# A change to a kernel

A Trainium2 kernel in raw Bass. Each change is traced through the code before it is run; then its result is given, and at the end why.

## The inputs

From the reference program:

~~~python
D_MODEL = 1024
BATCH = 1
SEQ = 512
DEPTH = 2
GRID_W = 64
CTX_LEN = 256
MLA_HEADS = 8
QK_NOPE = 64
QK_ROPE = 32
V_HEAD = 64
Q_LORA = 384
KV_LORA = 256
AXIS_ROPE = QK_ROPE // 2
ROPE_BASE = 10000.0
Q_BLOCK = 128
FNET_GROUPS = 4
FNET_GROUP_W = 64
FNET_W = FNET_GROUPS * FNET_GROUP_W
HYENA_W = 256
HYENA_CONV = 3
FILTER_EMB = 33
FILTER_ORDER = 64
DECAY_TARGET = 1e-2
FAST_DECAY_PCT = 0.3
SLOW_DECAY_PCT = 1.5
MLA_W = MLA_HEADS * V_HEAD
MIX_W = MLA_W + FNET_W + HYENA_W
OFF_Q = 0
OFF_KV = OFF_Q + Q_LORA
OFF_KR = OFF_KV + KV_LORA
OFF_F = OFF_KR + QK_ROPE
OFF_H = OFF_F + FNET_W
IN_W = OFF_H + 3 * HYENA_W
D_FF = 4 * D_MODEL
N_MOD = 6
EPS = 1e-6
N_MIXERS = 2
N_A_LAYERS = (DEPTH + 1) // 2
N_B_LAYERS = DEPTH // 2
HG_EXPAND = 128
HG_HEADS = D_MODEL // HG_EXPAND
HG_KDIM = HG_EXPAND
HG_VDIM = D_MODEL // HG_HEADS
HG_CHUNK = 32
ATT_HEAD_DIM = 128
ATT_HEADS = D_MODEL // ATT_HEAD_DIM
DILATED_GROUPS = ((128, 1), (512, 4), (2048, 16))
ROPE_THETA = 500000.0
def setup_inputs(seed=0):
    out = dict(first_inputs(seed))
    for name, value in second_inputs(seed + 1).items():
        if name != "x":
            out[name + "_2"] = value
    return out
def setup_inputs(seed=0):
    import zlib
    import numpy as np
    out = dict(_drawn_inputs(seed))
    spreads = {}
    factors = {'ctx': 3.389,
     'norm1_g': 2.864,
     'q_norm_g': 8.0,
     'kv_norm_g': 7.142,
     'hy_conv_b': 8.0,
     'hy_b1': 8.0,
     'hy_freq': 8.0,
     'hy_b2': 8.0}
    for name, (base, spread) in spreads.items():
        noise = np.random.default_rng([zlib.crc32(name.encode()), seed]).standard_normal(out[name].shape)
        drawn = base * np.exp(spread * noise) if base else spread * noise
        out[name] = jnp.asarray(drawn.astype(out[name].dtype))
    for name, factor in factors.items():
        out[name] = (out[name] * factor).astype(out[name].dtype)
    return out
~~~

## The kernel

This version passes the check below. Parts that the changes do not touch are left out, as marked.

~~~python
import itertools
import math
from contextlib import ExitStack, contextmanager
import numpy as np
import concourse.bass as bass
from concourse import mybir
F32 = mybir.dt.float32
F32R = mybir.dt.float32r
I32 = mybir.dt.int32
ALU = mybir.AluOpType
ACT = mybir.ActivationFunctionType
AX = mybir.AxisListType.X
P = 128
D = 1024
KD = D // P
LX, LC = 512, 256
T = LX + LC
X_COLS, C_COLS = (0, LX), (LX, T)
DEPTH = 2
# ... lines 20 to 47 left out
class Signal:
    def __init__(self, nc, name, step=1):
        self.sem = nc.alloc_semaphore(name)
        self.step, self.start, self.sent = step, 0, 0
        self.turn = None
    @property
    def one(self):
        self.sent += 1
        return self.sem, self.step
    def at(self, n):
        value = (self.start + n) * self.step
        return value if self.turn is None else value + self.turn[0] * (self.turn[1] * self.step)
    @property
    def up(self):
        return self.sem, self.step
# ... lines 63 to 65 left out
class Signals:
# ... lines 67 to 69 left out
        def signal(key, name, step=1):
# ... lines 71 to 91 left out
        self.landed = signal("landed", "tables_landed", 16)
# ... lines 93 to 115 left out
    def landing(self, name):
        return self.called(name, 16)
# ... lines 118 to 131 left out
        before = list(self.named)
# ... lines 133 to 141 left out
        before = {s: s.start for s in self.all()}
# ... lines 143 to 188 left out
        self.needs, self.after, self.weights_first = needs, after, weights_first
        self.square, self.wide, self.sums, self.by_pool, self.slow = square, None, None, False, False
# ... lines 191 to 196 left out
    for at in itertools.chain((BEFORE,), main):
# ... lines 198 to 214 left out
class Region:
    def __init__(self, S, M, slots, banks):
        self.S, self.M, self.slots, self.banks = S, M, slots, banks
        self.jobs, self.units, self.sides, self.taken = [], [], [], {}
        self.landed, self.loaded = [0] * RING, M.loaded
        M.loaded = 0
# ... lines 221 to 263 left out
    def freed(self, u):
        former = self.units[u].former
# ... lines 266 to 273 left out
    def wait_done(self, eng, j):
        done = self.S.by_act if j.engine == "act" else self.S.by_dve
        eng.wait_ge(done.sem, done.at(j.nth))
    def sync(self, sp):
        S, M = self.S, self.M
# ... lines 279 to 287 left out
        S, M = self.S, self.M
# ... lines 289 to 338 left out
        S = self.S
# ... lines 340 to 351 left out
        S = self.S
# ... lines 353 to 366 left out
    def gpsimd(self, pool):
        S, M = self.S, self.M
        for j in self.jobs:
            if j.by_pool:
                n = j.n
                for done, added, nth, dst, i in ((S.sq_act, S.sq_add, j.square_nth, j.square[1], 0),
                                                 (S["wide_act"], S["wide_add"], j.wide_nth, j.wide[1], 1)):
                    pool.wait_ge(done.sem, done.at(nth + 1))
                    pool.wait_ge(added.sem, added.at(nth))
                    pool.tensor_tensor(dst, dst, M.sq[:, i, 0:n], ALU.add).then_inc(*added.one)
# ... lines 377 to 380 left out
        S, M, unit = self.S, self.M, self.units[u]
        landed = S.weights[u % RING]
# ... lines 383 to 387 left out
        S, M = self.S, self.M
# ... lines 389 to 437 left out
        S, M, unit = self.S, self.M, self.units[u]
# ... lines 439 to 441 left out
    def vector(self, dve):
        S, M = self.S, self.M
# ... lines 444 to 449 left out
        for j in self.jobs:
# ... lines 451 to 462 left out
            if j.square and not j.by_pool:
# ... lines 464 to 467 left out
                else:
                    dve.tensor_tensor(dst, dst, M.sq[:, 0, 0:n], ALU.add).then_inc(*S.sq_add.one)
            if j.wide and not j.by_pool:
# ... lines 471 to 474 left out
                else:
                    dve.tensor_tensor(dst, dst, M.sq[:, 1, 0:n], ALU.add).then_inc(*S["wide_add"].one)
# ... lines 477 to 481 left out
        self.M.loaded = len(ahead)
# ... lines 483 to 505 left out
        self.S, self.M, self.src, self.a, self.b, self.width = R.S, R.M, src, a, b, width
# ... lines 507 to 516 left out
    def at(self, step):
        return self.start + min(self.lag + step, self.limit)
# ... lines 519 to 525 left out
        S, M, n = self.S, self.M, self.first
# ... lines 527 to 534 left out
        M, a, b = self.M, self.a, self.b
# ... lines 536 to 541 left out
        S = self.S
# ... lines 543 to 546 left out
    def high_parts(self, act, step, pace=0.5):
        S, a, b = self.S, self.a, self.b
# ... lines 549 to 562 left out
        S, a, b = self.S, self.a, self.b
# ... lines 564 to 568 left out
        S = self.S
# ... lines 570 to 573 left out
        S, a, b = self.S, self.a, self.b
# ... lines 575 to 600 left out
        S, M, n, a, b = self.S, self.M, self.first, self.a, self.b
        half = a // (b - a)
# ... lines 603 to 615 left out
        S, M, a, b = self.S, self.M, self.a, self.b
        n, half = self.first, a // (b - a)
# ... lines 618 to 633 left out
        S, M, a, b = self.S, self.M, self.a, self.b
        yield from super().vector(dve)
        yield self.at(8) + 1
        half = a // (b - a)
# ... lines 638 to 649 left out
class BorderThread(NormThread):
    SECOND_BANK = 6
    def __init__(self, R, y, last, *args):
        self.y, self.last, self.sums = y, last, R.n_sums
# ... lines 654 to 658 left out
    def tensor(self, pe):
        S, M, n, a, b = self.S, self.M, self.post, self.a, self.b
        yield self.start + 1.3
        pe.wait_ge(S["sums_added"].sem, S["sums_added"].at(self.sums))
# ... lines 663 to 674 left out
        S, M, n = self.S, self.M, self.post
# ... lines 676 to 688 left out
        S, M, n, a, b = self.S, self.M, self.post, self.a, self.b
# ... lines 690 to 701 left out
        S, M, n, a, b = self.S, self.M, self.post, self.a, self.b
# ... lines 703 to 710 left out
        S = self.S
# ... lines 712 to 714 left out
        S, n = self.S, self.post
# ... lines 716 to 734 left out
class LeaveThread(Thread):
    def __init__(self, R, B, dst, border, half, start):
        self.R, self.S, self.M, self.tok, self.dst, self.border, self.start = R, R.S, R.M, B.tokens, dst, border, start
        self.half = half
        self.items = [(2 * half + t, kh) for t in range(2) for kh in range(2)]
        self.banks = (0, 1, 2, 3) if half else (6,) * 4
        self.former = [R.taken[b] for b in self.banks] if half else []
# ... lines 742 to 749 left out
    def tensor(self, pe):
        S, M = self.S, self.M
        for i, ((t, kh), bank) in enumerate(zip(self.items, self.banks)):
# ... lines 753 to 755 left out
            if self.half:
                self.R.wait_done(pe, self.former[i])
# ... lines 758 to 763 left out
        S, M = self.S, self.M
# ... lines 765 to 778 left out
        S = self.S
# ... lines 780 to 789 left out
        self.S, self.blocks, self.split, self.lo, self.hi, self.start = R.S, blocks, split, lo, hi, start
# ... lines 791 to 802 left out
        S = self.S
# ... lines 804 to 808 left out
class SideThread(Thread):
    SUM_BANK = 6
    WIDE = 512
    def __init__(self, R, plan, sw, sa, start, pitch, gains, lag=2, free=()):
        self.S, self.M, self.plan, self.sw, self.sa = R.S, R.M, plan, sw, sa
        self.gains, self.lag, self.free = gains, lag, free
        self.times, self.done = [start], [0]
# ... lines 816 to 819 left out
    def at(self, u, k):
        return self.times[u] + (self.times[u + 1] - self.times[u]) * k / KD
# ... lines 822 to 825 left out
    def sync(self, sp):
        S, n = self.S, 4 * len(self.plan)
        for i in range(n):
            u, q = divmod(i, 4)
            former, r = divmod(i - 2, 4)
# ... lines 831 to 834 left out
            if i >= 2 and r == 3:
                sp.wait_ge(S.side_acc.sem, S.side_acc.at(former + 1))
            elif i >= 2:
                sp.wait_ge(S.side_step.sem, S.side_step.at(self.done[former] + (2 * r + 2) * self.plan[former][0].n))
# ... lines 839 to 841 left out
    def tensor(self, pe):
        S, M = self.S, self.M
        for u, (side, _) in enumerate(self.plan):
# ... lines 845 to 848 left out
            for c in range(side.n):
                sums = self.column(u, c)
# ... lines 851 to 856 left out
    def vector(self, dve):
        S, M = self.S, self.M
        for u, (side, _) in enumerate(self.plan):
            for k in range(KD):
# ... lines 861 to 867 left out
                for c in range(side.n):
                    col = M.cond[:, k, side.c0 + c:side.c0 + c + 1]
# ... lines 870 to 873 left out
                    else:
                        dve.wait_ge(S.side_step.sem, S.side_step.at(self.done[u] + (k - 1) * side.n + c + 1))
# ... lines 876 to 883 left out
        S, M, sides = self.side.S, self.side.M, self.side
# ... lines 885 to 907 left out
def norm(nc, S, M, src, kt, width, groups, out, scale, bias=None, split=None, k0=0, add=None, summed=None):
    lo, hi = groups[0][0], groups[-1][1]
    w = hi - lo
    sq, rs, tmp = M.sq, M.rs, M.tmp
    with S.stage(nc) as block:
        @block.scalar
        def _(act):
            for k in range(0, kt if summed is None else 0, 2):
                if k >= 2:
                    act.wait_ge(S.summed.sem, S.summed.at(k - 1))
                act.activation(sq[:, 0, 0:w], src(k, lo, hi), ACT.Square).then_inc(*S.sq_act.one)
# ... lines 919 to 939 left out
        def _(dve):
# ... lines 941 to 944 left out
            for k in range(1, kt if summed is None else 0, 2):
                if k >= 2:
                    dve.wait_ge(S.summed.sem, S.summed.at(k - 1))
                dve.tensor_tensor(sq[:, 1, 0:w], src(k, lo, hi), src(k, lo, hi), ALU.mult).then_inc(*S.sq_dve.one)
# ... lines 949 to 1027 left out
    with S.stage(nc, own=True) as block:
# ... lines 1029 to 1045 left out
        self.M, self.owner = M, {}
# ... lines 1047 to 1052 left out
        self.nc, self.S, self.M, self.io, self.l = nc, S, M, io, l
        self.banks = BankOwners(M)
        self.last = l == DEPTH - 1
# ... lines 1056 to 1078 left out
class FourierThread(Thread):
    def __init__(self, X, sb, lo, length, banks, t_in, t_ch, t_tok, before=None):
        self.X, self.lo, self.length, self.nt, self.banks = X, lo, length, length // P, banks
        self.t_in, self.t_ch, self.t_tok, self.before = t_in, t_ch, t_tok, before
# ... lines 1083 to 1086 left out
        self.landed = 1 + (before is not None)
    def sync(self, sp):
        X, S = self.X, self.X.S
        yield self.t_in
        if not self.before:
            sp.dma_start(X.chan[:, :], X.io["fnet_channels"]).then_inc(*S.landing("channels_landed").one)
        else:
            sp.wait_ge(S["fourier_acc"].sem, S["fourier_acc"].at(self.f0))
        sp.dma_start(self.tok[:, :, :, :], X.io[f"fnet_tokens_{self.length}"])\
            .then_inc(*S.landing("token_tables_landed").one)
    def tensor(self, pe):
        X, S, M, nt, lo = self.X, self.X.S, self.X.M, self.nt, self.lo
        yield self.t_ch
        if not self.before:
            pe.wait_ge(S.landing("channels_landed").sem, S.landing("channels_landed").at(1))
# ... lines 1102 to 1122 left out
        S, M = self.X.S, self.X.M
# ... lines 1124 to 1131 left out
        S, M = self.X.S, self.X.M
# ... lines 1133 to 1137 left out
class LatentThread(Thread):
    def __init__(self, X, t_kv, t_q):
        self.X, self.t_kv, self.t_q = X, t_kv, t_q
        groups = [X_COLS] if X.last else [X_COLS, C_COLS]
        M = X.M
        self.parts = [(3, 2, KV_LORA, [X_COLS, C_COLS], lambda i: M.f[:, i, :], (4, 5), M.rs[:, :], "kv_norm_g"),
                      (0, 3, Q_LORA, groups, lambda i: X.q_squares[:, i, :], (6, 7), M.sq[:, 0, :], "q_norm_g")]
    def scalar(self, act):
        X, S, M = self.X, self.X.S, self.X.M
# ... lines 1147 to 1162 left out
    def tensor(self, pe):
        X, S, M = self.X, self.X.S, self.X.M
        done = 0
        for part, (_, n, _, groups, squares, banks, _, _) in enumerate(self.parts):
# ... lines 1167 to 1169 left out
            for i in range(n):
                done += 1
                pe.wait_ge(S["latent_sq"].sem, S["latent_sq"].at(done))
                for bank, (a, b) in zip(banks, groups):
                    mm = pe.matmul(M.ps[:, bank, 0:b - a], M.ones[:, :], squares(i)[:, a:b], start=i == 0,
                                   stop=i == n - 1)
            mm.then_inc(*S["latent_sum"].one)
    def vector(self, dve):
        X, S, M = self.X, self.X.S, self.X.M
        for part, (k0, n, _, groups, _, _, rs, gain) in enumerate(self.parts):
# ... lines 1180 to 1182 left out
            for i in range(n):
                c = M.p[:, k0 + i, 0:w]
                dve.scalar_tensor_tensor(c, c, M.col(gain, X.l, i), rs[:, 0:w], ALU.mult, ALU.mult)\
                    .then_inc(*S["latent"].one)
class ValueThread(Thread):
    BANKS = (2, 3, 4, 5)
    def __init__(self, X, t_in, start):
        self.X, self.t_in, self.start = X, t_in, start
    def sync(self, sp):
        X, S = self.X, self.X.S
        yield self.t_in
        src = X.io["w_ukv"][X.l].rearrange("(k p) (h n) -> p k h n", p=P, n=P)
        sp.dma_start(X.wkv[:, :, :, :], src).then_inc(*S.landing("w_ukv_landed").one)
    def tensor(self, pe):
        X, S, M = self.X, self.X.S, self.X.M
        yield self.start
        landed = S.landing("w_ukv_landed")
# ... lines 1200 to 1209 left out
        X, S, M = self.X, self.X.S, self.X.M
# ... lines 1211 to 1214 left out
class KeyRopeThread(Thread):
    BANK = 6
    def __init__(self, X, t_in, start):
        self.X, self.t_in, self.start = X, t_in, start
    def sync(self, sp):
        X, S = self.X, self.X.S
        yield self.t_in
        landed = S.landing("rope_landed")
# ... lines 1223 to 1226 left out
    def tensor(self, pe):
        X, S, M = self.X, self.X.S, self.X.M
        yield self.start
        landed = S.landing("rope_landed")
# ... lines 1231 to 1234 left out
    def vector(self, dve):
        X, S, M = self.X, self.X.S, self.X.M
        yield self.start + 0.5
        r = slice(NOPE, QK)
        landed = S.landing("rope_landed")
# ... lines 1240 to 1249 left out
class HeadThread(Thread):
    def __init__(self, X, head, start, banks):
        self.X, self.head, self.start, self.banks = X, head, start, banks
        self.n_act = 3 if X.last else 4
        X.heads.append(self)
    def needs(self):
        S, h = self.X.S, self.head
        return [(S["head_kept"], self.n_act * (h + 1)), (S["head_roped"], h + 1)]
    def freed(self, eng):
        X = self.X
        if self.head >= 2:
            eng.wait_ge(X.S.scores.sem, X.S.scores.at(X.per_head * (self.head - 1)))
    def tensor(self, pe):
        X, S, M, h = self.X, self.X.S, self.X.M, self.head
        a, b, c = self.banks
        done = self.n_act * h
# ... lines 1266 to 1269 left out
        X.banks.claim(pe, a, (S["head_kept"], done + 1), (S["head_rope_part"], 2 * h + 2))
# ... lines 1271 to 1273 left out
        X.banks.claim(pe, b, (S["head_kept"], done + 2))
# ... lines 1275 to 1277 left out
        X.banks.claim(pe, c, (S["head_kept"], done + self.n_act))
# ... lines 1279 to 1281 left out
        if not X.last:
# ... lines 1283 to 1286 left out
    def scalar(self, act):
        X, S, M, h = self.X, self.X.S, self.X.M, self.head
# ... lines 1289 to 1302 left out
        if not X.last:
            act.activation(q[0:QK, LX:T], M.ps[0:QK, c, LC:2 * LC], ACT.Copy, scale=scale).then_inc(*kept.one)
    def vector(self, dve):
        X, S, M, h = self.X, self.X.S, self.X.M, self.head
# ... lines 1307 to 1323 left out
class QueryWeights(Thread):
    def __init__(self, X, t_in):
        self.X, self.t_in = X, t_in
    def sync(self, sp):
        X, S = self.X, self.X.S
        yield self.t_in
        for k in range(3):
            src = X.io["w_uq"][X.l][k * P:(k + 1) * P, :].rearrange("p (h n) -> p h n", n=QK)
            sp.dma_start(X.wq[:, k, :, 0:QK], src).then_inc(*S.landing("w_uq_landed").one)
    def gpsimd(self, pool):
        X, S = self.X, self.X.S
        yield self.t_in + 1
        landed = S.landing("w_uq_landed")
# ... lines 1337 to 1339 left out
        for half in range(2):
# ... lines 1341 to 1343 left out
class AttendThread(Thread):
    S_BANK, T_BANK, Y_BANK = 0, 3, 5
    def __init__(self, X, start, width):
        self.X, self.start, self.width = X, start, width
        self.units = []
        for h in range(HEADS):
            self.units += [(h, i * 2 * P, 0, T) for i in range(2)] + ([] if X.last else [(h, LX, LX, LC)])
    def at(self, u, inside):
        return self.start + u * self.width + inside
# ... lines 1353 to 1356 left out
        X, S, M, units = self.X, self.X.S, self.X.M, self.units
# ... lines 1358 to 1412 left out
    def scalar(self, act):
        X, S, M, units = self.X, self.X.S, self.X.M, self.units
        t_ps = X.flat[:, self.T_BANK * 512:self.T_BANK * 512 + T]
        def keep(u, i):
# ... lines 1417 to 1420 left out
            if i == 0 and u == 1:
                act.wait_ge(S["fourier_acc"].sem, S["fourier_acc"].at(2 if X.last else 4))
# ... lines 1423 to 1444 left out
    def vector(self, dve):
        X, S, M, units = self.X, self.X.S, self.X.M, self.units
# ... lines 1447 to 1460 left out
        def store(u):
# ... lines 1462 to 1464 left out
            if h >= 4 and u % X.per_head == 0 and h % 2 == 0:
                dve.wait_ge(S["hyena_out"].sem, S["hyena_out"].at(2 if X.last else 4))
# ... lines 1467 to 1480 left out
class HyenaThread(Thread):
    def __init__(self, X, sb, lo, length, t_in, t_conv, t_z, t_f, t_b, before=None):
        self.X, self.lo, self.length, self.nt, self.before = X, lo, length, length // P, before
# ... lines 1484 to 1491 left out
    def col(self, b):
        return self.X.M.p[:, 8 + b, self.lo:self.lo + self.length]
    def sync(self, sp):
        X, S = self.X, self.X.S
# ... lines 1496 to 1498 left out
        sp.dma_start(self.ta[:, :, :, :], X.io[f"hy_ta_{self.length}"]).then_inc(*S.landing("hyena_ta_landed").one)
        yield self.t_in[1]
        sp.wait_ge(S["fourier_acc"].sem, S["fourier_acc"].at(2 if X.last else 4))
        if self.before:
            sp.wait_ge(S["hyena_mixed"].sem, S["hyena_mixed"].at(self.f0))
        sp.dma_start(self.kf[:, :, :, :], X.filters[X.l, self.length]).then_inc(*S.landing("hyena_kf_landed").one)
    def tensor(self, pe):
        X, S, M, nt, length = self.X, self.X.S, self.X.M, self.nt, self.length
        yield self.t_z
        for b in range(2):
# ... lines 1509 to 1511 left out
            for t in range(nt):
                tr = pe.transpose(M.ps[:, bank, t * P:(t + 1) * P], self.col(4 + b)[:, t * P:(t + 1) * P],
                                  M.ident[:, :])
            tr.then_inc(*S["hyena_turned"].one)
        for f in range(nt):
            yield self.t_f[f]
            bank = 6 + f % 2
            if f == 0:
                landed = S.landing("hyena_ta_landed")
# ... lines 1521 to 1539 left out
        S, M = self.X.S, self.X.M
# ... lines 1541 to 1548 left out
    def convolve(self, dve, b):
        X, S, M, n = self.X, self.X.S, self.X.M, self.length
        w = lambda j: M.col("hy_conv_w", X.l, 6 * j + b)
        u, s = self.col(b), X.conv[:, b % 2, 0:n]
        step = S["conv_step"]
        chain(dve, step, dve.tensor_scalar(s, u, w(1), M.col("hy_conv_b", X.l, b), ALU.mult, ALU.add))
        chain(dve, step, dve.scalar_tensor_tensor(s[:, 1:n], u[:, 0:n - 1], w(0), s[:, 1:n], ALU.mult, ALU.add))
        chain(dve, step, dve.scalar_tensor_tensor(u[:, 0:n - 1], u[:, 1:n], w(2), s[:, 0:n - 1], ALU.mult, ALU.add))
        chain(dve, step, dve.tensor_copy(u[:, n - 1:n], s[:, n - 1:n]))
    def vector(self, dve):
        X, S, M = self.X, self.X.S, self.X.M
        m = X.m
        for n, b in enumerate((2, 4, 3, 5, 0, 1)):
            yield self.t_conv + n * self.length / 220
            self.convolve(dve, b)
            if b >= 4:
                dve.tensor_tensor(self.col(b), self.col(b - 2), self.col(b), ALU.mult).then_inc(*S["hyena_z"].one)
        for f in range(self.nt):
            yield self.t_f[f] + 3.5
            if f == 0:
                landed = S.landing("hyena_kf_landed")
                dve.wait_ge(landed.sem, landed.at(2 if self.before else 1))
                dve.wait_ge(S["fourier_acc"].sem, S["fourier_acc"].at(2 if X.last else 4))
# ... lines 1572 to 1579 left out
            step = S["conv_step"]
# ... lines 1581 to 1583 left out
            chain(dve, step, dve.tensor_tensor(m[:, 1, :], zc, k1, ALU.mult))
            dve.tensor_tensor(y0, y0, m[:, 0, :], ALU.add)
            dve.tensor_tensor(y1, y1, m[:, 1, :], ALU.subtract).then_inc(*S["hyena_mixed"].one)
        for b in range(2):
            yield self.t_b[b] + 7 * self.length / LX
            dve.wait_ge(S["hyena_acc"].sem, S["hyena_acc"].at(self.z0 + b + 1))
            z, x0 = self.col(4 + b), self.col(b)
            part = S["hyena_part"]
            dve.scalar_tensor_tensor(z, z, M.col("hy_d", X.l, b), M.ps[:, 6 + b, 0:self.length], ALU.mult, ALU.add)\
# ... lines 1593 to 1596 left out
    def __init__(self, X, units, start, after=None):
        self.X, self.units, self.start, self.after = X, units, start, after
    def sync(self, sp):
        X = self.X
# ... lines 1601 to 1606 left out
        X.M.loaded = len(self.units)
def mixers(nc, S, M, io, l):
    with ExitStack() as ctx:
        base = (nc.sbuf_base + 31) // 32 * 32
        ctx.enter_context(nc.sbuf_tensor(f"mixer_slab{l}", [P, int(MIX_KB * 256)], F32))
        X = MixerBuffers(nc, S, M, io, l, base)
        X.base, X.heads, X.filters = base, [], M.filters
        both = not X.last
# ... lines 1615 to 1620 left out
        for j, at in enumerate(starts):
# ... lines 1622 to 1637 left out
class NetworkBuffers:
    def __init__(self, nc, M):
# ... lines 1640 to 1659 left out
        M.sums = self.at("sums", [P, 3, LX], 142)
        M.wide = M.sums[:, 0, :]
# ... lines 1662 to 1664 left out
    def at(self, name, shape, n, dtype=F32):
        return self.nc.alloc_sbuf_tensor_at(name, shape, dtype, offset=self.kb(n))
SIDES_IN, SIDES_LATE = range(4, 8), range(8, 12)
SIDE_PITCH = 6.4, 4.7
def first_layer(nc, S, M, io, l, B=None):
    last = l == DEPTH - 1
    groups = [X_COLS, C_COLS]
    outer = [X_COLS] if last else groups
    side = lambda a: 0 if a < LX else 1
    x = lambda k, a, b: M.x[:, k, a:b]
    with ExitStack() as ctx:
        if l == 0:
            with ExitStack() as inner:
# ... lines 1678 to 1680 left out
                M.scr = [t[:, :, :].rearrange("p a n -> p (a n)")[:, 0:1024] for t in (M.f, M.sq)]
# ... lines 1682 to 1702 left out
    def residual(m):
        def add(e, acc, b, g):
            if m == 5 and not last:
# ... lines 1706 to 1714 left out
    def squared_twice(js):
        for j in squared(js):
            b, (a, e) = j.where
            j.wide = (M.x[:, b, a:e], M.wide[:, a:e], b == 0, M.col("final_norm_g", k=b))
        return js
    with ExitStack() as ctx:
        if last:
# ... lines 1722 to 1731 left out
        tails = [t[:, :, 512:768] for t in (M.f, M.sq)]
        if last:
# ... lines 1734 to 1763 left out
        normed = norms(out_tail(units, h, residual(2)), 2 * l + 1, 3, gains=0 if last else 1)
        n_up = D_FF // D
        jobs_a_unit = 2 * len(outer)
        if last:
            plan, gains = [(other[1], j) for j in range(12)], {11: (3,)}
            side0 = R.jobs[-1].at + 1 + 2 * len(outer) * n_late
            pitch = ((n_up - 0.3) * 8 * jobs_a_unit - 2 * len(outer) * n_late) / 12,
        else:
            plan = [(own[0], j) for j in SIDES_LATE] + [(own[1], j) for j in range(12)] + [(other[0], j) for j in range(12)]
            gains = {1: (0, (1,)), len(SIDES_LATE) + 11: (1,), len(plan) - 1: (2,)}
            side0, pitch = 0, SIDE_PITCH
        SideThread(R, plan, sw, sa, side0, pitch, gains, free=[(S["block_lo"], len(mixed.blocks))] if last else ())
        for i in range(n_up):
# ... lines 1777 to 1797 left out
            mark = squared_twice if last else squared
# ... lines 1799 to 1803 left out
        if not last:
# ... lines 1805 to 1814 left out
        if last:
# ... lines 1816 to 1822 left out
class RotaryTableThread(Thread):
# ... lines 1824 to 1826 left out
    def sync(self, sp):
# ... lines 1828 to 1831 left out
        sp.dma_start(B.positions[:, :], io["positions_2"].to_broadcast([ROT, LX])).then_inc(*S.landing("positions_landed").one)
        sp.dma_start(B.rot_params[:, :], io["rot_params"]).then_inc(*S.landing("positions_landed").one)
        sp.dma_start(M.resets[:, :], io["chunk_resets"]).then_inc(*S.landing("chunk_tables_landed").one)
        sp.dma_start(M.causal[:, :], io["chunk_causal"]).then_inc(*S.landing("chunk_tables_landed").one)
    def vector(self, dve):
# ... lines 1837 to 1841 left out
        dve.tensor_scalar(M.eps_ones[:, :], M.ones[:, :], EPS, None, ALU.mult).then_inc(*S["eps_ones"].one)
        landed = S.landing("positions_landed")
# ... lines 1844 to 1857 left out
        dve.tensor_tensor(M.entry_gain[:, :], M.col("final_norm_g", n=KD), M.gain2[:, 0, :], ALU.mult)\
# ... lines 1859 to 1866 left out
class RecurrenceThread(Thread):
    N_CHUNKS = LX // CHUNK
    def __init__(self, R, B, n, jobs, mix, tail):
        self.R, self.S, self.M, self.B, self.n, self.jobs, self.mix, self.tail = R, R.S, R.M, B, n, jobs, mix, tail
        self.former = [R.taken[b] for b in range(3, BANKS) if n == 0 and b in R.taken]
        self.norms = R.norms
        R.sides.append(self)
    def later(self, step, inside):
        return self.jobs[3].at + (inside if self.tail else step)
    def tensor(self, pe):
        S, M, B, n, R = self.S, self.M, self.B, self.n, self.R
        yield self.jobs[2].at
        for j in self.former:
# ... lines 1880 to 1902 left out
        for m in range(self.N_CHUNKS - 1):
            t, i = divmod(m, 4)
# ... lines 1905 to 1919 left out
        pe.matmul(M.ps[:, 6, :], M.ones[:, :], B.sqs, start=True, stop=True).then_inc(*S["rec_sum"].one)
# ... lines 1921 to 1986 left out
    def vector(self, dve):
# ... lines 1988 to 1990 left out
        if n == 0:
            landed = S.landing("chunk_tables_landed")
# ... lines 1993 to 2021 left out
        for m in range(self.N_CHUNKS - 1):
            t, i = divmod(m, 4)
# ... lines 2024 to 2036 left out
class RecurrenceBuffers:
    def __init__(self, nc, M, at):
# ... lines 2039 to 2042 left out
        f, sq = (t[:, :, :].rearrange("p a b -> p (a b)") for t in (M.f, M.sq))
        self.sqs, self.rn, self.vf = (f[:, i * LX:(i + 1) * LX] for i in range(3))
        self.at, self.ket, self.v = (sq[:, i * LX:(i + 1) * LX] for i in range(3))
# ... lines 2046 to 2075 left out
class DilatedThread(Thread):
    STEPS, ITEMS = 6, 4
    def __init__(self, R, B, n, ends, k_jobs, following):
# ... lines 2079 to 2083 left out
        self.former = [R.taken[b] for b in range(3, BANKS) if n == 0 and b in R.taken]
        R.sides.append(self)
    def at(self, u, inside=0):
        ends = self.following if self.following else [self.ends[-1]] * self.STEPS
        return ends[u] + (0 if self.following else inside)
# ... lines 2089 to 2099 left out
    def tensor(self, pe):
        S, M, n = self.S, self.M, self.n
        qk, v, base = self.B.qk[n % 2], self.B.v[n % 2], n * self.ITEMS
        p_t = lambda i: M.sq[:, i % 2, :].rearrange("p (k q) -> p k q", q=P)
        for u in range(self.STEPS):
# ... lines 2105 to 2125 left out
            if u < self.ITEMS:
                if u == 0:
                    for j in self.former:
# ... lines 2129 to 2137 left out
    def scalar(self, act):
        S, M, base = self.S, self.M, self.n * self.ITEMS
        for u in range(self.ITEMS + 1):
            yield self.at(u)
            if u >= 1:
                i = u - 1
                act.wait_ge(S.turned.sem, S.turned.at(base + i + 1))
                act.activation(M.sq[:, i % 2, :], self.t_ps, ACT.Copy).then_inc(*S.probs_t.one)
# ... lines 2146 to 2222 left out
def dilated(R, io, h, B, normed):
# ... lines 2224 to 2273 left out
    last = []
    for n, (ends, k_jobs) in enumerate(heads):
        following = heads[n + 1][0] if n + 1 < H2 else None
        if not following:
            last.append(SplitThread(R, [(b, M.y[:, b, :]) for b in range(KD - 1)], h, 0, LX, ends[-1],
# ... lines 2279 to 2283 left out
    last.append(SplitThread(R, [(KD - 1, M.y[:, KD - 1, :])], h, 0, LX, ends[-1], [(S.stored, H2)]))
    return {**last[0].needs(), **last[1].needs()}
FFN_PARTS = ((0, 4), (4, 4), (8, 3))
N_LATE = 3
def second_network(nc, S, M, io, R, B, entered):
    gx = [X_COLS]
    h, hid, mix, slots = B.h, B.hid, B.mix, B.slots
    def summed(js, gain):
        for j in js:
            b, (a, e) = j.where
            j.sums = (M.y[:, b, a:e], M.x[:, b, a:e], M.gain2[:, gain, b:b + 1], M.sums[:, :, a:e], b == 0)
# ... lines 2295 to 2419 left out
class Memory:
    def __init__(self, nc, ctx):
        def sb(name, shape, dt=F32):
            return ctx.enter_context(nc.sbuf_tensor(name, shape, dt))
# ... lines 2424 to 2429 left out
        self.cond = sb("cond", [P, KD, 3])
        self.count = 0
        self.sq = sb("sq", [P, 2, T])
        self.tmp = self.sq
# ... lines 2434 to 2442 left out
        self.ones = sb("ones", [P, P])
# ... lines 2444 to 2449 left out
    def col(self, name, l=0, k=0, n=1):
# ... lines 2451 to 2454 left out
class VectorThread(Thread):
# ... lines 2456 to 2472 left out
    def gpsimd(self, pool):
# ... lines 2474 to 2476 left out
        pool.memset(M.ones[:, :], 1.0)
# ... lines 2478 to 2480 left out
    def fetch(self, eng, pieces):
        S = self.X.S
        eng.wait_ge(S["rows_cleared"].sem, S["rows_cleared"].at(1))
        for to, src in pieces:
            eng.dma_start(to, src).then_inc(*S.landing("vectors_landed").one)
    def sync(self, sp):
        yield -3
        sp.dma_start(self.X.M.ident[:, :], self.X.io["ident"]).then_inc(*self.X.S.landing("identity_landed").one)
# ... lines 2489 to 2492 left out
        self.fetch(act, self.pieces[self.half:])
        yield -2
        act.wait_ge(S["vectors_turned"].sem, S["vectors_turned"].at(1))
        act.activation(M.vec[:, :], M.ps[:, self.BANK, 0:N_ROWS], ACT.Copy).then_inc(*S["vectors"].one)
    def tensor(self, pe):
        X, S, M = self.X, self.X.S, self.X.M
        yield -2
        for landed, n in ((S.landing("identity_landed"), 1), (S.landing("vectors_landed"), len(self.pieces)),
                          (S["constants"], 1)):
            pe.wait_ge(landed.sem, landed.at(n))
        X.banks.claim(pe, self.BANK, (S["vectors"], 1))
        for t in range(4):
            tr = pe.transpose(M.ps[:, self.BANK, t * P:(t + 1) * P], self.rows[:, t, :], M.ident[:, :])
        tr.then_inc(*S["vectors_turned"].one)
def gain_products(dve, M, s, norms=(0, 1)):
    def gain(dst, m, side, g):
        return dve.scalar_tensor_tensor(dst, M.mods[s][:, m * KD:(m + 1) * KD, side], 1.0, g, ALU.add, ALU.mult)
    l = s % DEPTH
    if s < DEPTH:
        for j in norms:
            name = ("norm1_g", "norm2_g")[j]
            for side in range(2):
                o = gain(M.gain[:, 2 * l + j, side, :], 1 + 3 * j, side, M.col(name, l, n=KD))
    else:
        for j, m in enumerate((1, 2, 4, 5)):
            o = gain(M.gain2[:, 4 * l + j, :], m, 0, M.col("norm_g_2", l, j * KD, n=KD))
    return o
class ModulationThread(Thread):
# ... lines 2521 to 2528 stand in the diff
        X, S = self.X, self.X.S
# ... lines 2530 to 2536 stand in the diff
                .then_inc(*S.landing(f"modulation_weights_{u % self.SLOTS}").one)
    def scalar(self, act):
        X, S, M = self.X, self.X.S, self.X.M
        yield 0
# ... lines 2541 to 2547 stand in the diff
                act.wait_ge(S["modulation_turned"].sem, S["modulation_turned"].at(j))
            act.activation(self.rows, M.ps[0:2, self.SUM_BANK, :], ACT.Copy).then_inc(*S["modulation_row"].one)
# ... lines 2550 to 2561 stand in the diff
                    X.banks.claim(pe, self.SUM_BANK, (S["modulation_row"], j + 1))
                for k in range(KD // 2):
                    mm = pe.matmul(M.ps[0:2, self.SUM_BANK, :], M.cond[:, 4 * half + k, 0:2],
                                   X.wm[:, u % self.SLOTS, k, :], start=half == 0 and k == 0,
                                   stop=half == 1 and k == KD // 2 - 1)
                mm.then_inc(*S["modulation_used"].one)
            if u and half == 0:
                yield self.at(u) + self.pitch / 2
                pe.wait_ge(S["modulation_row"].sem, S["modulation_row"].at(j))
                for b in range(4):
                    at = 8 * (j - 1) + 2 * b
# ... lines 2573 to 2580 stand in the diff
        m = dve.tensor_tensor(M.mods[0][:, 0:4 * n, :], M.ps[:, self.TURN_BANK, 0:8 * n].rearrange("p (u s) -> p u s", s=2),
                              bias, ALU.add)
        m.then_inc(*S["modulation_kept"].one)
        dve.wait_ge(S["modulation_kept"].sem, S["modulation_kept"].at(1))
        gain_products(dve, M, 0, (0,))
class EntryRootThread(Thread):
    BANKS = (2, 3)
    def __init__(self, X, start):
        self.X, self.start = X, start
    def tensor(self, pe):
        X, S, M = self.X, self.X.S, self.X.M
        yield self.start
        pe.wait_ge(S["tokens_summed"].sem, S["tokens_summed"].at(T // P))
        for bank, (a, b) in zip(self.BANKS, (X_COLS, C_COLS)):
            X.banks.claim(pe, bank, (S["entry_ln"], 1))
            mm = pe.matmul(M.ps[:, bank, 0:b - a], M.ones[:, :], M.ssum[:, a:b], start=True, stop=True)
        mm.then_inc(*S["entry_sum"].one)
    def scalar(self, act):
        S, M = self.X.S, self.X.M
        yield self.start + 1
        act.preload_act_table_set("natural_log")
        act.wait_ge(S["entry_sum"].sem, S["entry_sum"].at(1))
        for bank, (a, b) in zip(self.BANKS, (X_COLS, C_COLS)):
            o = act.activation(M.rs[:, a:b], M.ps[:, bank, 0:b - a], ACT.Ln, scale=1.0 / D, bias=M.eps[:, 0:1])
        o.then_inc(*S["entry_ln"].one)
        act.wait_ge(S["entry_ln"].sem, S["entry_ln"].at(1))
        act.activation(M.rs[:, 0:T], M.rs[:, 0:T], ACT.Exp, scale=-0.5)
class LowerThread(Thread):
    def __init__(self, X, lb, start):
        self.X, self.lb, self.start = X, lb, start
    def vector(self, dve):
# ... lines 2612 to 2614 left out
        dve.tensor_copy(M.hgain[:, :], M.col("hgrn_norm_g_2", n=KD))
        b = M.col("hgrn_lower_bounds_2", n=KD)
# ... lines 2617 to 2628 left out
class EnterThread(Thread):
    BANKS = (2, 3)
    def __init__(self, X, start, pitch):
        self.X, self.start, self.pitch = X, start, pitch
        M = X.M
        self.tok = [t[:, :, :].rearrange("p a n -> p (a n)")[:, 0:D] for t in (M.f, M.sq)]
    def sync(self, sp):
        X, S = self.X, self.X.S
        for t in range(T // P):
            yield self.start + (t - 2) * self.pitch
            if t >= 2:
                sp.wait_ge(S["tokens_turned"].sem, S["tokens_turned"].at(2 * t - 2))
            src = X.io["x"][0][t * P:(t + 1) * P, :] if t < LX // P else X.io["ctx"][0][(t - 4) * P:(t - 3) * P, :]
            sp.dma_start(self.tok[t % 2], src).then_inc(*S.landing(f"tokens_landed_{t % 2}").one)
    def tensor(self, pe):
        X, S, M = self.X, self.X.S, self.X.M
        for t in range(T // P):
            yield self.start + t * self.pitch
            landed = S.landing(f"tokens_landed_{t % 2}")
            pe.wait_ge(landed.sem, landed.at(t // 2 + 1))
            for half in range(2):
# ... lines 2650 to 2654 left out
                tr.then_inc(*S["tokens_turned"].one)
    def square(self, t):
        return self.X.squares[t % 2]
    def vector(self, dve):
        X, S, M = self.X, self.X.S, self.X.M
        for t in range(T // P):
            yield self.start + t * self.pitch + 2
# ... lines 2662 to 2664 left out
    def scalar(self, act):
        X, S, M = self.X, self.X.S, self.X.M
        for t in range(T // P):
            yield self.start + t * self.pitch + 0.1
            for half in range(2):
                act.wait_ge(S["tokens_turned"].sem, S["tokens_turned"].at(2 * t + half + 1))
# ... lines 2671 to 2678 left out
class FilterTables:
    def __init__(self, nc, ctx, S, io, length):
# ... lines 2681 to 2685 left out
        self.emb_landed, self.landed = S.landing(f"filter_emb_{length}"), S.landing(f"filter_tables_{length}")
# ... lines 2687 to 2693 left out
class FilterThread(Thread):
# ... lines 2695 to 2713 left out
    def sync(self, sp):
        X, S, T_ = self.X, self.X.S, self.tables
        weights = S.landing(f"filter{self.i}_weights")
# ... lines 2717 to 2725 left out
        sp.dma_start(X.M.filters[self.l, T_.length], self.kf).then_inc(*S.landing("filters_stored").one)
    def tensor(self, pe):
        X, S, M, T_, b = self.X, self.X.S, self.X.M, self.tables, self.bank
        n, nt, made = T_.length, T_.nt, self.made
        weights = S.landing(f"filter{self.i}_weights")
# ... lines 2731 to 2750 left out
        for t in range(nt):
            self.wait(pe, "abs", t + 1)
            mm = pe.matmul(M.ps[:, 6, :], M.ones[:, :], self.mag[:, t, :], start=t == 0, stop=t == nt - 1)
# ... lines 2754 to 2766 left out
    def scalar(self, act):
        T_ = self.tables
# ... lines 2769 to 2776 left out
    def vector(self, dve):
        X, S, M, T_, made, step = self.X, self.X.S, self.X.M, self.tables, self.made, self.X.S.dve
        n, nt, b = T_.length, T_.nt, self.bank
        b1, b2, fr = (M.col(name, self.l)[0:ORDER] for name in ("hy_b1", "hy_b2", "hy_freq"))
# ... lines 2781 to 2790 left out
        for t in range(nt):
# ... lines 2792 to 2796 left out
            chain(dve, step, dve.tensor_tensor(self.filt[:, t, :], M.ps[:, (b, 5)[t % 2], :], T_.decay[:, t, :],
# ... lines 2798 to 2802 left out
        chain(dve, step, dve.tensor_copy(self.half, M.ps[:, 6, 0:HY]))
        chain(dve, step, dve.tensor_tensor(self.inv[:, :], self.half, M.ps[:, 6, HY:2 * HY], ALU.add))
        chain(dve, step, dve.tensor_scalar(self.inv[:, :], self.inv[:, :], float(n), None, ALU.mult))
# ... lines 2806 to 2816 left out
class StoredThread(Thread):
    def __init__(self, X, at, n):
        self.X, self.at, self.n = X, at, n
    def sync(self, sp):
        yield self.at
        stored = self.X.S.landing("filters_stored")
        sp.wait_ge(stored.sem, stored.at(self.n))
def opening(nc, S, M, io):
    M.filters = {(l, n): nc.dram_tensor(f"filters_{l}_{n}", [P, n // P, 2, HY], F32, kind="Internal").ap()
                 for l, n in ((0, LX), (0, LC), (1, LX))}
    with ExitStack() as ctx:
        X = Opening(S, M, io)
        X.wm = ctx.enter_context(nc.sbuf_tensor("wm", [P, ModulationThread.SLOTS, KD // 2, ModulationThread.WIDE], F32))
# ... lines 2830 to 2933 left out
~~~

## The check

Each version is built for the chip and then run in the instruction-level simulator with its race detector on. The run must end, and the outputs must be finite and agree with the reference within bounds. A version can fail by a data race, a semaphore race, a deadlock, NaN or inf, wrong values, a read of memory that it has not written, or a refusal by the build. The simulator fills memory that was never written with NaN and refuses most reads of bytes that still belong to an earlier tile.

## Change 1, to the kernel above

~~~diff
--- before.py
+++ after.py
@@ -2521,8 +2521,11 @@
     SLOTS = 3
     WIDE = 512
     SUM_BANK, TURN_BANK = 0, 1
+    BY_PE = 2
     def __init__(self, X, rows, start, pitch, n):
         self.X, self.rows, self.start, self.pitch, self.n = X, rows, start, pitch, n
+        self.sums = [t[:, :, :].rearrange("p a n -> p (a n)")[:, 0:1024].rearrange("p (c n) -> p c n", c=2)
+                     for t in (X.M.f, X.M.sq)]
     def at(self, u):
         return self.start + u * self.pitch
     def sync(self, sp):
@@ -2530,7 +2533,11 @@
         for u in range(2 * self.n):
             yield self.at(u - self.SLOTS)
             if u >= self.SLOTS:
-                sp.wait_ge(S["modulation_used"].sem, S["modulation_used"].at(u - self.SLOTS + 1))
+                former = u - self.SLOTS
+                if former < 2 * self.BY_PE:
+                    sp.wait_ge(S["modulation_used"].sem, S["modulation_used"].at(former + 1))
+                else:
+                    sp.wait_ge(S["modulation_step"].sem, S["modulation_step"].at(KD * (former - 2 * self.BY_PE + 1)))
             j, half = divmod(u, 2)
             sp.dma_start(X.wm[:, u % self.SLOTS, :, :],
                          cut(X.io["w_mod"][0], half * D // 2, (half + 1) * D // 2, j * self.WIDE, self.WIDE).src)\
@@ -2541,7 +2548,7 @@
         act.wait_ge(S["vectors"].sem, S["vectors"].at(1))
         act.activation(M.cond[:, :, :].rearrange("p k s -> p s k"),
                        M.col("c", n=24).rearrange("p (s k) -> p s k", s=3), ACT.Silu).then_inc(*S["condition"].one)
-        for j in range(self.n):
+        for j in range(self.BY_PE):
             yield self.at(2 * j + 2)
             act.wait_ge(S["modulation_used"].sem, S["modulation_used"].at(2 * j + 2))
             if j:
@@ -2550,12 +2557,12 @@
     def tensor(self, pe):
         X, S, M, n = self.X, self.X.S, self.X.M, self.n
         X.banks.claim(pe, self.TURN_BANK, (S["modulation_kept"], 1))
-        for u in range(2 * n + 1):
+        for u in range(2 * self.BY_PE + 1):
             j, half = divmod(u, 2)
             yield self.at(u)
             if u == 0:
                 pe.wait_ge(S["condition"].sem, S["condition"].at(1))
-            if u < 2 * n:
+            if u < 2 * self.BY_PE:
                 landed = S.landing(f"modulation_weights_{u % self.SLOTS}")
                 pe.wait_ge(landed.sem, landed.at(u // self.SLOTS + 1))
                 if half == 0:
@@ -2573,8 +2580,38 @@
                     tr = pe.transpose(M.ps[:, self.TURN_BANK, at:at + 2], self.rows[:, b * P:(b + 1) * P],
                                       M.ident[0:2, 0:2])
                 tr.then_inc(*S["modulation_turned"].one)
+        for j in range(self.BY_PE, n):
+            yield self.at(2 * j + 2) + self.pitch / 2
+            pe.wait_ge(S["modulation_step"].sem, S["modulation_step"].at(2 * KD * (j - self.BY_PE + 1)))
+            for b in range(4):
+                for c in range(2):
+                    at = 8 * j + 2 * b + c
+                    mm = pe.matmul(M.ps[:, self.TURN_BANK, at:at + 1], self.sums[j - self.BY_PE][:, c, b * P:(b + 1) * P], M.ones[:, 0:1],
+                                   start=True, stop=True)
+            mm.then_inc(*S["modulation_turned"].one)
     def vector(self, dve):
         X, S, M, n = self.X, self.X.S, self.X.M, self.n
+        step = S["modulation_step"]
+        done = 0
+        for u in range(2 * self.BY_PE, 2 * n):
+            j, half = divmod(u, 2)
+            for k in range(KD // 2):
+                yield self.at(u) + self.pitch * k / 4
+                if half == 0 and k == 0:
+                    dve.wait_ge(S["tokens_turned"].sem, S["tokens_turned"].at(2 * (T // P - 1 + j - self.BY_PE)))
+                if k == 0:
+                    landed = S.landing(f"modulation_weights_{u % self.SLOTS}")
+                    dve.wait_ge(landed.sem, landed.at(u // self.SLOTS + 1))
+                w = X.wm[:, u % self.SLOTS, k, :]
+                for c in range(2):
+                    a, col = self.sums[j - self.BY_PE][:, c, :], M.cond[:, 4 * half + k, c:c + 1]
+                    if half == 0 and k == 0:
+                        o = dve.tensor_scalar(a, w, col, None, ALU.mult)
+                    else:
+                        dve.wait_ge(step.sem, step.at(done - 1))
+                        o = dve.scalar_tensor_tensor(a, w, col, a, ALU.mult, ALU.add)
+                    o.then_inc(*step.one)
+                    done += 1
         yield self.at(2 * n) + self.pitch
         dve.wait_ge(S["modulation_turned"].sem, S["modulation_turned"].at(n))
         bias = M.col("b_mod", 0, n=4 * n).unsqueeze(2).to_broadcast([P, 4 * n, 2])
~~~

### Trace

1. Hunks in order.
 - Hunk 1: adds `BY_PE = 2` and `self.sums`, two [128, 2, 512] views of the first 1024 columns of `M.f` and `M.sq`.
 - Hunk 2 (`sync`): for u >= 3, the free-slot wait splits between `modulation_used` and the new `modulation_step`.
 - Hunk 3 (`scalar`): the row copy runs for j = 0, 1 only.
 - Hunk 4 (`tensor`): the weight matmuls run for u = 0..3, and the loop ends at u = 4.
 - Hunk 5 (`tensor`, then `vector`): PE sums partitions against `M.ones[:, 0:1]` into bank 1. DVE accumulates the weighted rows into `sums`.

2. Value of n. The unchanged end writes `M.mods[0][:, 0:4 * n, :]`, and `gain_products(dve, M, 0, (0,))` reads m = 1, columns 8..15. The two sums allow j - 2 in {0, 1}, so n <= 4. Sixteen columns need n >= 4. So n = 4 fits both; the call itself is left out.

3. Views. `M.sq` is `[P, 2, T]`, 1536 floats a partition, and 1024 fit. `M.f` is viewed the same way in `EnterThread`, with `[:, 0:D]` and D = 1024. No space is allocated. `X.M` is already read in `EnterThread.__init__`, so the name exists on X.

4. SP slots. Units u = 0..7 use slots 0,1,2,0,1,2,0,1.
 - u = 3, 4, 5, 6 have former = 0..3 and wait `modulation_used` at 1, 2, 3, 4. PE increments it once for each u = 0..3, which gives exactly 4.
 - u = 7 has former = 4 and waits `modulation_step` at 8 * 1 = 8. Unit 4 makes 4 k times 2 c = 8 steps, all reading slot 1, which is the slot u = 7 refills.
 
 The DVE queue is FIFO and every step carries its own completion increment, so value 8 covers all reads of that slot. The refill is ordered.

5. Landing counts on DVE. `landed.at(u // self.SLOTS + 1)` gives 2 (slot 1), 2 (slot 2), 3 (slot 0), 3 (slot 1) for u = 4, 5, 6, 7. Loads per slot are 3, 3, 2, so slot 0 gets u = 0, 3, 6 and slot 1 gets u = 1, 4, 7. Each count names the right load. Can two loads of one slot be in flight on one semaphore? Each refill follows a wait on use of the former load, and that use waited for its landing, so no.

6. DVE accumulation, j = 2.
 - u = 4, k = 0: c = 0 and c = 1 use `tensor_scalar` with done = 0 and 1, which initialises both halves.
 - k = 1, c = 0: done = 2 waits at 1, so the write with index 0 to the same half is complete.
 - k = 1, c = 1: done = 3 waits at 2.
 - Middle, u = 5, k = 0: half = 1, done = 8, waits at 7, so index 6 (c = 0, k = 3) is finished.
 - Last of j = 2: done = 15 waits at 14.
 - j = 3 starts at done = 16 and 17 with fresh `tensor_scalar` writes into `sums[1]`; its last instruction has done = 31 and waits at 30.
 
 The Trainium skill (VectorE page) says that the pipeline drain does not make a same-engine read-after-write safe; here each read of `a` has a semaphore wait on its producer.

7. Operands. `a` and `w` are fp32 SBUF tensors starting at partition 0, and `col` is a [P, 1] column, also at partition 0. `scalar_tensor_tensor` then has two SBUF inputs in one quadrant, so the skill's different-quadrant hang does not apply. A [P, 1] scalar column is the form `convolve` already passes through `M.col`.

8. Does DVE read `M.cond` before ACT wrote it? `vector` has no wait on `condition`. DVE waits for slot 1 at landing 2, the load of u = 4. SP issues that after `modulation_used` at 2. PE's u = 1 matmul increments it, and PE came past `pe.wait_ge(S["condition"].sem, ...)` at u = 0. ACT's single Silu activation writes all of `M.cond` and carries that signal. The chain ACT, PE, SP, DMA, DVE orders the read on every schedule.

9. Token buffers. `tok[0]` is `M.f` and holds t = 0, 2, 4; `tok[1]` is `M.sq` and holds t = 1, 3, 5. The DVE wait is `2 * (T // P - 1 + j - 2)`, with T // P = 6: 10 for j = 2, 12 for j = 3. The transposes increment twice per t, so 10 means t = 4 is fully read and 12 means t = 5. No later token DMA exists. `sums[0]` and `sums[1]` overwrite only after the last transposing read, and their contents come from the first `tensor_scalar`. The printed signal is on the PE transposes that consume `tok`.

10. Other users of those bytes. Anything running beside the tokens already has to keep off columns 0..1023. `EntryRootThread` uses `M.ssum` and `M.rs`. The bodies holding `X.squares`, the filter buffers and the `rows` argument are left out, so a user of these bytes after the tokens cannot be excluded from print.

11. PE side. The u loop is 0..4. At u = 2 it transposes j - 1 = 0 into columns 0..7, at u = 4 j - 1 = 1 into 8..15, after `modulation_row` at 1 and 2; ACT copies exactly two rows. ACT's j = 1 wait on `modulation_turned` at 1 is met at u = 2.
 The new loop waits `modulation_step` at 16 for j = 2 and at 32 for j = 3, which match step 6. It adds one `modulation_turned` each, total 4, the value DVE waits with `at(n)`.

12. PSUM values. Column `8 * j + 2 * b + c` runs 16..31, and the final read takes 0..31. The stationary operand is [128, 128], the moving one [128, 1], so the output is [128, 1]: sum over p of sums[p, c, 128 b + m]. That matches the transposed layout, with s = c. Does `start=True` on each column spoil earlier ones? The skill's PSUM page says the first matmul clears bits over the bank, not data, and nothing accumulates here afterwards. Columns 0..31 stay intact. DVE reads bank 1 only after value 4.

13. `M.ones` is written by Pool, and PE waits `constants` in `VectorThread` at time -2, before these matmuls. Where that signal is attached is left out, but `EntryRootThread` relies on the same operand on the same queue.

14. Semaphore races. `modulation_step` is incremented by DVE alone, and `modulation_turned` by PE alone. Each wait has one source of increments, in queue order.

15. Deadlock. DVE at `at(4)` blocks until token 4 is transposed; PE blocks at `at(6) + pitch / 2` on 16 steps; SP blocks at `at(4)` on 8 steps before loading u = 7. A cycle arises if a token DMA sits behind SP's wait, or if the DVE token sums needed to free squares sit behind DVE's wait. The start and pitch of both threads are left out. Token 4 is requested at `start + 2 * pitch` and turned at `start + 4 * pitch`, so if `at(4)` falls at or past the turning of token 4, every request precedes SP's wait. u = 7 itself is not needed by the eight steps of u = 4, so there is no cycle inside the thread. The question stays open only through the unseen times.

16. Weighing. All printed counts, layouts and orderings agree. The riskiest new access is the DVE write over the token buffers; it is closed by `S["tokens_turned"].at(2 * (T // P - 1 + j - self.BY_PE))`. Remaining doubt is first a queue-order deadlock from unseen start times, then an unseen later user of `M.f` or `M.sq`. The forecast is a pass.

Verdict before the run: it passes the check (chance of passing: 72 in 100).

### Result

The version passed the check. It also gave the right result on a Trainium2 chip.

## Why change 1 passed

A near version deadlocked:

~~~text
DeadlockException: Deadlock detected!
simulate(): machine quiescent with 13 timeline(s) still parked — deadlock:
  Core 0: DVE waits for PE, PE waits for DVE.
  Core 0: DVE is stuck at I-733 (EventSemaphore, just before kernel.py:2611): modulation_turned (Sem202) is 2 and must be >= 3. PE I-369 (Matmult, kernel.py:2588) would add 1, but comes 24 instructions after I-339, where PE is stuck; 9 more instructions would add to it.
  Core 0: PE is stuck at I-339 (Matmult, kernel.py:2635): filter1_kf (Sem167) is 1 and must be >= 2. DVE I-739 (TensorTensor, kernel.py:2851) would add 1, but comes 4 instructions after I-733, where DVE is stuck; 2 more instructions would add to it.
[cut]
~~~

From that version to this one (the hunks that bear on the fault; 2 others are left out):

~~~diff
--- before.py
+++ after.py
@@ -2525,5 +2525,6 @@
     def __init__(self, X, rows, start, pitch, n):
         self.X, self.rows, self.start, self.pitch, self.n = X, rows, start, pitch, n
-        self.sums = X.M.f[:, :, :].rearrange("p a n -> p (a n)")[:, 0:1024].rearrange("p (c n) -> p c n", c=2)
+        self.sums = [t[:, :, :].rearrange("p a n -> p (a n)")[:, 0:1024].rearrange("p (c n) -> p c n", c=2)
+                     for t in (X.M.f, X.M.sq)]
     def at(self, u):
         return self.start + u * self.pitch
@@ -2593,13 +2594,10 @@
         step = S["modulation_step"]
         done = 0
-        last = 2 * max(range(0, T // P, 2)) + 2
         for u in range(2 * self.BY_PE, 2 * n):
             j, half = divmod(u, 2)
             for k in range(KD // 2):
                 yield self.at(u) + self.pitch * k / 4
-                if done == 0:
-                    dve.wait_ge(S["tokens_turned"].sem, S["tokens_turned"].at(last))
-                if half == 0 and k == 0 and j > self.BY_PE:
-                    dve.wait_ge(S["modulation_turned"].sem, S["modulation_turned"].at(j))
+                if half == 0 and k == 0:
+                    dve.wait_ge(S["tokens_turned"].sem, S["tokens_turned"].at(2 * (T // P - 1 + j - self.BY_PE)))
                 if k == 0:
                     landed = S.landing(f"modulation_weights_{u % self.SLOTS}")
~~~

The place most easily broken is DVE's reuse of the sum buffer between j = 2 and j = 3. With one buffer, the near version had to hold DVE on `S["modulation_turned"].at(j)`, value 3, at `self.at(6)`. PE's j = 2 column sums, which bring that value, are yielded later, at `self.at(2 * j + 2) + self.pitch / 2`, that is `at(6)` plus half a pitch.

The message shows the cycle: DVE I-733 needs `modulation_turned` 3, and PE I-369 is 24 instructions behind I-339. PE is stuck at I-339 on `filter1_kf`, which needs DVE I-739, four instructions behind I-733. The rule, from the code and the message: an in-order queue must not wait for another engine's signal that sits behind work needing this queue's later instructions.

Here `self.sums[j - self.BY_PE]` gives j = 3 its own buffer, in `M.sq`, so that wait is gone. For the buffers themselves, DVE now awaits only the token transposes: `2 * (T // P - 1 + j - self.BY_PE)` gives 10 for `M.f` and 12 for `M.sq`. The remaining wait, `at(n)` = 4, is at `self.at(2 * n) + self.pitch`, half a pitch after PE's j = 3 sums, and PE's own waits on 16 and 32 steps follow DVE's yields. How threads merge into queues is left out.

The trace in hindsight. The forecast was right. Steps 6, 9 and 11 decided it: steps on each half are ordered, the token waits are 10 and 12, and `modulation_turned` reaches 4. 

Step 15 left the deadlock open over token DMAs and token sums, and did not consider a PE wait on DVE's filter signal, `filter1_kf`, through which the near version's cycle ran; nor did it compare the printed `pitch / 2` offsets. The pass settles that open doubt and step 10's later user of `M.f` or `M.sq` for this build. Steps 2, 10, 13 and 15 rested partly on left-out lines.

To carry over. When work moves to another engine and its buffer is reused, compare the printed issue times of each new cross-engine wait and of its producer, and check what else sits ahead of that producer on its queue. A second buffer can remove the wait altogether.
